# A change to a kernel

A Trainium2 kernel in raw Bass. Each change is traced through the code before it is run; then its result is given, and at the end why.

## The inputs

From the reference program:

~~~python
D_MODEL = 1024
BATCH = 1
SEQ = 256
DEPTH = 2
HEAD_DIM = 64
ATTN_SCALE = HEAD_DIM ** -0.5
ROPE_THETA = 10000.0
Q_BLOCK = 128
NEG_INF = -1e30
NORM_EPS = 1e-6
A_HEADS = D_MODEL // (4 * HEAD_DIM)
A_KV_HEADS = max(1, A_HEADS // 2)
A_WINDOW = 128
B_HEADS = D_MODEL // (4 * HEAD_DIM)
B_KV_HEADS = 1
CMP_STRIDE = 16
CMP_LEN = 2 * CMP_STRIDE
CMP_HIDDEN = 4 * HEAD_DIM
SLC_LEN = 64
SLC_TOPK = 16
NSA_WINDOW = 512
SLC_FORCED_SCORE = 1e9
C_HEAD_DIM = 128
C_HEADS = D_MODEL // (2 * C_HEAD_DIM)
CONV_WIDTH = 4
GDN_CHUNK = 64
D_FF_RAW = -(-8 * D_MODEL // 3)
D_FF = -(-D_FF_RAW // 256) * 256
A_Q = A_HEADS * HEAD_DIM
A_KV = A_KV_HEADS * HEAD_DIM
B_Q = B_HEADS * HEAD_DIM
B_KV = B_KV_HEADS * HEAD_DIM
B_GATES = 3 * B_HEADS
C_QK = C_HEADS * C_HEAD_DIM
MIX_WIDTH = A_Q + B_Q + C_QK
IN_SPLITS = (A_Q, A_KV, A_KV, B_Q, B_KV, B_KV, B_KV, B_KV, B_KV, B_KV, B_GATES, 3 * C_QK, C_QK, C_HEADS, C_HEADS)
IN_WIDTH = sum(IN_SPLITS)
N_HEADS = 16
A_HEADS_2 = 8
def setup_inputs(seed=0):
    out = dict(first_inputs(seed))
    for name, value in second_inputs(seed + 1).items():
        if name != "x":
            out[name + "_2"] = value
    return out
def setup_inputs(seed=0):
    import zlib
    import numpy as np
    out = dict(_drawn_inputs(seed))
    spreads = {}
    factors = {'attn_sinks': 5.828,
     'cmp_pe_k': 8.0,
     'cmp_pe_v': 3.861,
     'idx_k_norm_2': 3.211,
     'ffn_norm_2': 2.752,
     'conv_b_2': 2.769,
     'final_norm_2': 2.835}
    for name, (base, spread) in spreads.items():
        noise = np.random.default_rng([zlib.crc32(name.encode()), seed]).standard_normal(out[name].shape)
        drawn = base * np.exp(spread * noise) if base else spread * noise
        out[name] = jnp.asarray(drawn.astype(out[name].dtype))
    for name, factor in factors.items():
        out[name] = (out[name] * factor).astype(out[name].dtype)
    return out
~~~

## The kernel

This version passes the check below. Parts that the changes do not touch are left out, as marked.

~~~python
import concourse.bass as bass
from concourse import mybir
from contextlib import ExitStack
F32 = mybir.dt.float32
F32R = mybir.dt.float32r
ALU = mybir.AluOpType
ACT = mybir.ActivationFunctionType
AX = mybir.AxisListType
P = 128
S = 256
QT = S // P
D = 1024
KT = D // P
# ... lines 14 to 16 left out
DFF = 2816
FT = DFF // P
CH = 512
HALF = KT * CH // 2
AHEAD = 3
ADA_L = 6 * D // CH
ADA = L1 * ADA_L
ADA_FIRST = 2 * D // CH
SLOTS = 3
# ... lines 26 to 40 left out
BIAS_W = 384
# ... lines 42 to 46 left out
CN = dict(cos=(0, 256), sin=(256, 256), ident=(512, 128), rot=(640, 128), ones=(768, 128), halves=(896, 128),
# ... lines 48 to 50 left out
CNW = 2894
class Chain:
    def __init__(self, eng, sem):
        self.eng, self.sem, self.n = eng, sem, 0
    def mark(self, ins):
        self.n += 1
        ins.then_inc(self.sem, 1)
    def wait(self):
        self.eng.wait_ge(self.sem, self.n)
    def __call__(self, ins):
        self.mark(ins)
        self.wait()
def hybrid_then_mixture(nc, xT, c, vec1, vec2, consts, dist, table, ada, w_mix, w_tok, w_cmp, w_out, w_gu, w_dn,
                        even_in, even_tail, odd_in, w_o2, w_up2, w_dn2, y, bias_dram,
                        bias_wide):
    phases = {}
# ... lines 67 to 69 left out
    ada_at = []
    KINDS = dict(columns=((2, 4), (1, 2, 3, 4)), tokens=((1, 3), (2, 3)), rows=((1, 3), (2, 3)),
                 down=((1, 2), (2,)), tail=((1, 4), (2, 3, 4)), compress=((), ()))
    def phase(name, kinds, size=HALF, ada_after=()):
        ph = phases[name] = dict(n0=count["chunk"], e0=count["event"], t0=count["tile"], u0=len(halves), chunks=len(kinds),
                                 at=[], kinds=kinds, tile_event=[])
        for j, kind in enumerate(kinds):
            ends, tiles = KINDS[kind]
            e, n = count["event"], count["chunk"]
            ph["at"].append(n)
            halves.extend((n, part, size, e + end) for part, end in enumerate(ends))
            ph["tile_event"].extend(e + t for t in tiles)
            count["event"] += ends[-1] if ends else 1
            chunk_end.append(("event", count["event"]))
            count["chunk"] += 1
            if j in ada_after:
                ada_chunks(1)
        count["tile"] = ph["t0"] + len(ph["tile_event"])
        ph["u1"] = len(halves)
    def ada_chunks(n):
        for _ in range(n):
            ada_at.append(count["chunk"])
# ... lines 92 to 107 stand in the diff
    phase("up0", UP)
    phase("down0", DOWN, FT * P // 2)
    phase("odd", ["columns"] * 4 + ["tokens"] * 2)
    phase("o1", OUT)
    phase("up1", UP)
    phase("down1", DOWN, FT * P // 2)
    late = [u for l in range(L1) for u in range(phases[f"out{l}"]["u0"], phases[f"out{l}"]["u0"] + AHEAD)]
    norm_input = [None, "out0", "dn0", "out1", "dn1", None, "o0", "down0", "o1", "down1"]
    in_place = 4
    split_norms = [n for n in range(len(norm_input) - 1) if n != in_place]
    norm_end = [KT * (n + 1 - (n >= in_place)) for n in range(len(norm_input))]
    ctx = ExitStack()
    with ctx:
        def sb(name, shape):
            return ctx.enter_context(nc.sbuf_tensor(name, shape, F32))
        def sem(name):
            return ctx.enter_context(nc.semaphore(name))
        first_byte = (nc.sbuf_base + 31) // 32 * 32
        ring = sb("ring", [P, SLOTS, KT * CH])
# ... lines 127 to 130 left out
        sizes = dict(ring=4 * SLOTS * KT * CH, h=4 * KT * S, mix=4 * KT * S, lg=4 * DEPTH * NG * S)
        x = sb("x", [P, KT, S])
        v1 = sb("v1", [P, L1, V1W])
        v2 = sb("v2", [P, 2, V2W])
        cn = sb("cn", [P, CNW])
        c_in = sb("c_in", [P, KT])
        c_silu = sb("c_silu", [P, KT])
        table_sb = sb("table_sb", [33, 16])
# ... lines 139 to 160 left out
        h_lo = split_part("h_lo", "h", 0, KT, S)
        mix_lo = split_part("mix_lo", "mix", 0, KT, S)
        hi_T = split_part("hi_T", "lg", 0, KT, S)
        w_hi = split_part("w_hi", "arena", 6656, AHEAD, HALF)
        act_lo = split_part("act_lo", "arena", 0, FT, S)
        act_hi = split_part("act_hi", "arena", 12800, FT, S)
        def view(at, *shape):
            size = 1
            for n in shape:
                size *= n
            flat = arena[:, at:at + size]
            if len(shape) == 1:
                return flat
            if len(shape) == 2:
                return flat.rearrange("p (a b) -> p a b", a=shape[0])
            return flat.rearrange("p (a b c) -> p a b c", a=shape[0], b=shape[1])
# ... lines 177 to 185 left out
        act_T = view(0, FT, S)
        cv = view(FT * S, 2, 2, S)
# ... lines 188 to 207 left out
        dist_sb = view(21056, 2, BIAS_W)[0:33]
        tab_rows = view(21824, 2, BIAS_W)[0:16]
# ... lines 210 to 216 stand in the diff
        wi = view(6400, QT, 16)
        max8 = view(6432, 8)
# ... lines 219 to 224 stand in the diff
        def vec_b(l, name):
            at, n = V2[name]
            return v2[:, l, at:at + n]
        def const(name):
            at, n = CN[name]
            return cn[:, at:at + n]
        ident = const("ident")
        upper = const("upper")
        def over(ap, n):
            return ap.rearrange("p (a m) -> p a m", a=1).to_broadcast([ap.shape[0], n, ap.shape[1]])
# ... lines 235 to 240 stand in the diff
        gemm_freed = sem("gemm_freed")
        c_ready = sem("c_ready")
        x_ready = sem("x_ready")
        acc_ready = sem("acc_ready")
        mod_ready = sem("mod_ready")
        mod_read = sem("mod_read")
        sq_ready = sem("sq_ready")
        ssq_ready = sem("ssq_ready")
        std_ready = sem("std_ready")
# ... lines 250 to 257 left out
        h_ready = sem("h_ready")
# ... lines 259 to 317 left out
        dve_chain = sem("dve_chain")
# ... lines 319 to 388 left out
        def _(sp):
            sp.dma_start(c_in[:, :], c).then_inc(c_loaded, 16)
            def load(n, src, size):
                if n >= SLOTS:
                    kind, value = chunk_end[n - SLOTS]
                    sp.wait_ge(gemm_ready if kind == "event" else acc_ready, value)
                sp.dma_start(ring[:, n % SLOTS, 0:size], src).then_inc(slot_in[n % SLOTS], 16)
            def load_phase(name, src, per_chunk, size):
                ph = phases[name]
                n0, e0, chunks = ph["n0"], ph["e0"], ph["chunks"]
                turns = (chunks - SLOTS) // SLOTS if per_chunk else 0
                for j in range(min(SLOTS, chunks)):
                    load(n0 + j, src[j], size)
                if turns > 1:
                    with sp.Fori(0, turns) as i:
                        for j in range(SLOTS):
                            sp.wait_ge(gemm_ready, i * (SLOTS * per_chunk) + e0 + per_chunk * (j + 1))
                            sp.dma_start(ring[:, (n0 + j) % SLOTS, 0:size].rearrange("p (a n) -> p a n", a=1),
                                         src[bass.ds(i * SLOTS + SLOTS + j, 1)].rearrange("a p n -> p a n"))\
                                .then_inc(slot_in[(n0 + j) % SLOTS], 16)
                    done = SLOTS * (turns + 1)
                else:
                    done = min(SLOTS, chunks)
                for j in range(done, chunks):
                    load(n0 + j, src[j], size)
            full = KT * CH
            def load_ada(m):
# ... lines 416 to 428 stand in the diff
                    if j % 2 == 0:
# ... lines 430 to 449 stand in the diff
            sp.wait_ge(gemm_freed, phases["even"]["t0"])
            for a in range(2):
                skewed = bass.AP(tensor=bias_wide.tensor, offset=a * 16 * P * BIAS_W + P - 1,
                                 ap=[[BIAS_W - 1, P], [P * BIAS_W, 16], [1, S]])
                sp.dma_start(bias2[:, a, :, :], skewed).then_inc(bias_in, 16)
            for j in range(SLOTS, phases["even"]["chunks"]):
                load(phases["even"]["n0"] + j, even_in[j], full)
            load(phases["tail"]["n0"], even_tail, KT * TAILW)
            load_phase("o0", w_o2[0], 0, full)
            load_phase("up0", w_up2[0], 4, full)
            load_phase("down0", w_dn2[0], 2, FT * P)
            load_phase("odd", odd_in, 0, full)
            load_phase("o1", w_o2[1], 0, full)
            load_phase("up1", w_up2[1], 4, full)
            load_phase("down1", w_dn2[1], 2, FT * P)
            sp.wait_ge(h_ready, norm_end[-1])
            sp.dma_start(y, h[:, :, :]).then_inc(y_out, 16)
            sp.wait_ge(y_out, 16)
        @block.tensor
        def _(pe):
            def chunk_in(n):
                pe.wait_ge(slot_in[n % SLOTS], 16 * (n // SLOTS + 1))
# ... lines 472 to 479 left out
            def split_half(u, cols):
                n, part, size, _ = halves[u]
                hi = w_hi[:, u % AHEAD, 0:size].rearrange("p (k n) -> p k n", n=cols)
                lo = w_lo[:, n % SLOTS, part * size:(part + 1) * size].rearrange("p (k n) -> p k n", n=cols)
# ... lines 484 to 491 left out
            def channel_tile(out, w, col, src, k0=0, ks=KT, first=None):
                (wh, wl), (xh, xl) = w, src
                for k in range(ks):
                    if first is not None:
                        pe.wait_ge(h_ready, first + k + 1)
                    last = three(out, (wh[:, k, col:col + P], wl[:, k, col:col + P]), (xh[:, k0 + k, :], xl[:, k0 + k, :]),
                                 k0 + k == 0, k0 + k == KT - 1)
                return last
            def token_tile(out, w, lo, hi, src, qt, k0=0, ks=KT):
                (wh, wl), (xh, xl) = w, src
# ... lines 502 to 506 left out
            def columns_chunk(name, nn, j, src, first=None, after=None):
                for part in range(2):
                    u = phases[name]["u0"] + 2 * nn + part
                    half_in(u)
                    w = split_half(u, CH // 2)
                    for m in range(2):
                        t = j + 2 * part + m
                        tile_free(name, t)
                        channel_tile(bank[:, t % 4, 0:S], w, m * P, src, first=first if t == 0 else None)\
                            .then_inc(gemm_ready, 1)
                        if after:
                            after(t)
            def tokens_chunk(name, nn, j):
                for part in range(2):
                    u = phases[name]["u0"] + 2 * nn + part
                    half_in(u)
                    w = split_half(u, CH // 2)
                    for qt in range(QT):
                        if part == 0:
                            tile_free(name, j + qt)
                        last = token_tile(bank[:, (j + qt) % 4, CH // 2 * part:CH // 2 * (part + 1)], w, 0, CH // 2,
                                          (hi_T, h_lo), qt)
                        if part == 1 or qt == QT - 1:
                            last.then_inc(gemm_ready, 1)
            def norm_sums(n):
                for k in range(KT):
                    if k % 2 == 0:
                        pe.wait_ge(sq_ready, 4 * n + k // 2 + 1)
                    last = nc.tensor.matmul(bank[:, 7, 0:S], const("ones"), h[:, k, :],
                                            start=(k == 0), stop=(k == KT - 1))
                last.then_inc(ssq_ready, 1)
            def modulations(m0, m1):
                for m in range(m0, m1):
# ... lines 540 to 546 stand in the diff
                u0, u1 = stages[name]
                def scores(u):
# ... lines 549 to 578 left out
                for u in range(u0, u1):
                    if m_next and u in (u0 + 1, u0 + 2):
                        modulations(m_next + u - u0 - 1, m_next + u - u0)
# ... lines 582 to 585 left out
            def delta_net(l, m_next):
                g0 = 15 * l
                u_end = stages[f"hybrid{l}"][1]
                def group(j, srcs, done):
                    if j >= 4:
                        pe.wait_ge(gt_copied, done)
                    for i, src in enumerate(srcs):
                        last = nc.tensor.transpose(bank[:, j % 4, i * P:i * P + P], src, ident)
# ... lines 594 to 606 left out
                modulations(m_next, m_next + 1)
                pe.wait_ge(scaled, l + 1)
                lists = [[kb[:, 4 * cc + i, :] for i in range(4)] for cc in range(2)] \
                    + [[kn[:, 4 * cc + i, :] for i in range(4)] for cc in range(2)] \
# ... lines 611 to 622 stand in the diff
                        if lv:
                            pe.wait_ge(x_upd, l * 2 * LEVELS + 2 * (lv - 1) + half + 1)
# ... lines 625 to 666 left out
                    group(13 + cc, [o_n[:, GH * cc + i, :] for i in range(GH)], g0 + 13)
            def projection(name, done):
# ... lines 669 to 675 stand in the diff
                    for part in range(2):
                        pe.wait_ge(w_lo_ready, split + part)
# ... lines 678 to 684 stand in the diff
                    for j in range(SLOTS):
                        one(j, i * (2 * SLOTS) + u0 + 2 * j + 1, i * (4 * SLOTS) + t0 + 4 * j - 3)
                for j in range(SLOTS * turns, 11):
                    one(j, u0 + 2 * j + 1, t0 + 4 * j - 3)
# ... lines 689 to 696 stand in the diff
                            pe.wait_ge(hidden_ready, done - (5 if part == 0 else 0))
                        u = ph["u0"] + 2 * j + part
                        half_in(u)
                        wh, wl = split_half(u, P)
                        for k in range(FT // 2):
                            kk = FT // 2 * part + k
# ... lines 703 to 717 stand in the diff
                def rotate(j):
                    if 8 <= j < 14:
# ... lines 720 to 725 left out
                for nn in range(5):
                    if nn in (2, 4):
                        modulations(m + nn // 2 - 1, m + nn // 2)
                    columns_chunk(f"in{l}", nn, 4 * nn, (hi_T, h_lo), norm_end[n] - KT, rotate)
                tokens_chunk(f"in{l}", 5, 20)
                modulations(m + 2, m + 3)
                for qt in range(QT):
                    tile_free(f"tok{l}", qt)
                for part in range(2):
                    u = phases[f"tok{l}"]["u0"] + part
                    half_in(u)
                    for qt in range(QT):
                        last = token_tile(bank[:, (22 + qt) % 4, 0:TOKW], split_half(u, TOKW), 0, TOKW, (hi_T, h_lo), qt,
                                          KT // 2 * part, KT // 2)
                        if part == 1 or qt == QT - 1:
                            last.then_inc(gemm_ready, 1)
                pe.wait_ge(xpe_ready, 2 * (l + 1))
                for kv in range(2):
                    nn = phases[f"cmp{l}"]["n0"] + kv
                    chunk_in(nn)
                    w = ring[:, nn % SLOTS, :].rearrange("p (k n) -> p k n", k=CMP_PAIRS)
# ... lines 747 to 751 left out
                    last.then_inc(gemm_ready, 1)
# ... lines 753 to 763 left out
                pe.wait_ge(gemm_freed, phases[f"out{l}"]["t0"])
                attention(f"hybrid{l}", m + 3)
# ... lines 766 to 774 stand in the diff
            n += 1
            for l, name in enumerate(("even", "odd")):
                norm_sums(n)
                j = 0
                for nn, kind in enumerate(phases[name]["kinds"]):
# ... lines 780 to 782 left out
                    else:
                        columns_chunk(name, nn, j, (hi_T, h_lo), norm_end[n] - KT)
                        j += 4
                if l == 0:
                    tile_free("tail", 0)
                    for part in range(2):
# ... lines 789 to 791 left out
                        last = channel_tile(bank[:, 0, 0:S], w, 0, (hi_T, h_lo), KT // 2 * part, KT // 2)
                        if part == 1:
                            last.then_inc(gemm_ready, 1)
                        for qt in range(QT):
                            last = token_tile(bank[:, 1 + qt, 0:16], w, P, P + 16, (hi_T, h_lo), qt, KT // 2 * part, KT // 2)
                            if part == 1 or qt == QT - 1:
                                last.then_inc(gemm_ready, 1)
# ... lines 799 to 815 left out
                else:
                    pe.wait_ge(gemm_freed, phases["o1"]["t0"])
# ... lines 818 to 825 stand in the diff
        @block.scalar
        def _(act):
            ch = Chain(act, act_chain)
            def norm_squares(n):
                ph = phases[norm_input[n]] if norm_input[n] else None
                for j in range(4):
                    if ph:
                        each = (ph["u1"] - ph["u0"]) // 4
                        ahead = [ph["u0"] + each * j + i + AHEAD for i in range(each)]
                        for u in ahead if j < 3 else ahead[:-1]:
                            high(u)
                        act.wait_ge(gemm_freed, ph["t0"] + 2 * j + 2)
                    elif n:
                        act.wait_ge(x_ready, 2 * j + 2)
                    nc.scalar.activation(h[:, 2 * j:2 * j + 2, :], x[:, 2 * j:2 * j + 2, :], ACT.Square)\
                        .then_inc(sq_ready, 1)
                act.wait_ge(ssq_ready, n + 1)
                nc.scalar.activation(std[:, :], bank[:, 7, 0:S], ACT.Sqrt, bias=const("eps"), scale=1.0 / D)\
                    .then_inc(std_ready, 1)
                if ph:
                    high(ahead[-1])
            def norm_high(n, shift=None):
                for k in range(KT):
                    act.wait_ge(hn_ready, KT * split_norms.index(n) + k + 1)
                    if shift is None:
                        ins = nc.scalar.activation(hi_T[:, k, :], h[:, k, :], ACT.Copy)
                    else:
                        ins = nc.scalar.activation(hi_T[:, k, :], h[:, k, :], ACT.Identity, bias=shift[:, k:k + 1])
                    ins.then_inc(h_hi_ready, 1)
            def high(u, turn=None, late_now=False):
                if u >= len(halves) or (u in late and not late_now):
                    return
                n, part, size, _ = halves[u]
                slot, arrived = n % SLOTS, 16 * (n // SLOTS + 1)
                if part == 0:
                    act.wait_ge(slot_in[slot], arrived if turn is None else turn * 16 + arrived)
                if u >= AHEAD:
                    used = halves[u - AHEAD][3]
                    act.wait_ge(gemm_ready, used if turn is None else turn * (4 * SLOTS) + used)
                nc.scalar.activation(w_hi[:, u % AHEAD, 0:size], ring[:, slot, part * size:(part + 1) * size], ACT.Copy)\
# ... lines 866 to 869 left out
            def take(name, j, dst, src, func=ACT.Copy):
                act.wait_ge(gemm_ready, phases[name]["tile_event"][j])
                nc.scalar.activation(dst, src, func).then_inc(gemm_freed, 1)
# ... lines 873 to 896 left out
            def delta_net(l):
# ... lines 898 to 905 left out
                nc.scalar.activation(hi_T[:, 0:4, :], mix[:, 0:4, :], ACT.Copy).then_inc(mix_hi_ready, 1)
# ... lines 907 to 946 left out
                for cc in range(2):
# ... lines 948 to 950 left out
                    nc.scalar.activation(hi_T[:, 4:8, cs], ps, ACT.Copy).then_inc(mix_hi_ready, 1)
# ... lines 952 to 955 left out
            def hidden_high(j):
                at = slice(2 * j, 2 * j + 2) if isinstance(j, int) else bass.ds(j * 2, 2)
# ... lines 958 to 964 stand in the diff
            act.wait_ge(tab_copied, 2)
# ... lines 966 to 972 stand in the diff
                if l == 0:
                    for u in range(AHEAD):
# ... lines 975 to 994 left out
                act.wait_ge(gemm_ready, phases[f"cmp{l}"]["e0"] + 2)
# ... lines 996 to 1004 left out
                norm_squares(n + 1)
                norm_high(n + 1, mod[:, l, 24:32])
                ph = phases[f"gu{l}"]
                def gate_chunk(j, turn=None):
                    step = 0 if turn is None else turn * (4 * SLOTS)
                    chunk = j if turn is None else turn * SLOTS + j
                    for b in range(2):
                        act.wait_ge(gemm_ready, step + ph["e0"] + 4 * j + 2 * b + 1)
# ... lines 1013 to 1026 left out
            for l, name in enumerate(("even", "odd")):
# ... lines 1028 to 1077 left out
                def value_chunk(j, turn=None):
# ... lines 1079 to 1084 left out
                    for b in range(2):
                        act.wait_ge(gemm_ready, step + ph["e0"] + 4 * j + 2 * b + 2)
# ... lines 1087 to 1106 left out
        def _(dve):
            V = nc.vector
            ch = Chain(dve, dve_chain)
            def normalise(n, scale, out, sig):
                dve.wait_ge(std_ready, n + 1)
# ... lines 1112 to 1115 left out
            def norm_low(n, shift=None):
                for k in range(KT):
                    dve.wait_ge(h_hi_ready, KT * split_norms.index(n) + k + 1)
                    if shift is None:
                        ins = V.tensor_tensor(h_lo[:, k, :], h[:, k, :], hi_T[:, k, :].bitcast(F32), ALU.subtract)
                    else:
                        ins = V.scalar_tensor_tensor(out=h_lo[:, k, :], in0=h[:, k, :], scalar=shift[:, k:k + 1],
                                                     in1=hi_T[:, k, :].bitcast(F32), op0=ALU.add, op1=ALU.subtract)
                    ins.then_inc(h_ready, 1)
                if norm_input[n]:
                    low(phases[norm_input[n]]["u1"] - 1 + AHEAD)
            def low(u, turn=None, late_now=False):
                if u >= len(halves) or (u in late and not late_now):
                    return
                n, part, size, _ = halves[u]
# ... lines 1131 to 1189 left out
            def delta_net(l):
# ... lines 1191 to 1204 left out
                V.tensor_scalar(a, a, 1.0, None, ALU.add).then_inc(g_arg, 1)
# ... lines 1206 to 1229 left out
                ch.wait()
# ... lines 1231 to 1240 left out
                ch.mark(V.tensor_tensor(Dm, Dm, over(upper, NCH), ALU.mult))
                ch.mark(V.tensor_tensor(kbg, kb[:, GH:NCH], along(eg[:, GH:NCH], GD), ALU.mult))
                ch.mark(V.tensor_tensor(kd, kn[:, 0:GH], along(ekd[:, 0:GH], GD), ALU.mult))
                V.tensor_tensor(qd, qn[:, GH:NCH], along(eg[:, GH:NCH], GD), ALU.mult).then_inc(scaled, 1)
                ch.wait()
                for b in range(4):
                    dve.wait_ge(kq_ready, 4 * l + b + 1)
                    ps = bank[:, KQ_BANKS[b], :].rearrange("p (i a n) -> p i a n", i=2, a=2)
                    ch.mark(V.tensor_tensor(MT[:, 2 * b:2 * b + 2], ps[:, :, 0, :], Dm[:, 2 * b:2 * b + 2], ALU.mult))
                    ch.mark(V.tensor_tensor(QKT[:, 2 * b:2 * b + 2], ps[:, :, 1, :], Dm[:, 2 * b:2 * b + 2], ALU.mult))
                ch.wait()
# ... lines 1252 to 1273 left out
                V.tensor_reduce(out=small[:, 144:152], in_=sq_tok, op=ALU.add, axis=AX.X).then_inc(g_arg, 1)
                dve.wait_ge(g_fun, 5 * l + 5)
                ch(V.reciprocal(small[:, 152:160], small[:, 152:160]))
                for cc in range(2):
                    cs = slice(GH * cc, GH * cc + GH)
                    ps = bank[:, 4 + 2 * cc, :].rearrange("p (a n) -> p a n", a=4)
                    ch.mark(V.tensor_tensor(o_n[:, cs], ps, along(small[:, 152 + GH * cc:156 + GH * cc], GD), ALU.mult))
                ch.wait()
# ... lines 1282 to 1284 left out
                    mix_low(3 * l + cc + 2, slice(4, 8), slice(cc * P, cc * P + P))
            def residual(name, gate):
# ... lines 1287 to 1297 stand in the diff
                        dve.wait_ge(mod_read, 2)
                    dve.wait_ge(gemm_ready, ph["tile_event"][k])
                    ps = bank[:, k % 4, 0:S]
                    if gate is None:
                        ins = V.tensor_tensor(x[:, k, :], x[:, k, :], ps, ALU.add)
                    else:
                        ins = V.scalar_tensor_tensor(out=x[:, k, :], in0=ps, scalar=gate[:, k:k + 1], in1=x[:, k, :],
                                                     op0=ALU.mult, op1=ALU.add)
# ... lines 1306 to 1310 left out
            def weigh(m):
                at = ada_at[m]
                dve.wait_ge(slot_in[at % SLOTS], 16 * (at // SLOTS + 1))
# ... lines 1314 to 1320 stand in the diff
                                                 op0=ALU.mult, op1=ALU.add)
                    if k < KT - 1:
                        ch(ins)
                ins.then_inc(acc_ready, 1)
            def modulation(l, m0, m1):
                at = MOD_COL + 4 * ADA_L * l
                ch(V.tensor_tensor(mod[:, l, 4 * m0:4 * m1], bank[:, 7, at + 4 * m0:at + 4 * m1],
                                   vec(l, "ada_b")[:, 4 * m0:4 * m1], ALU.add))
            def norm_gain(l, part):
                return V.scalar_tensor_tensor(out=gain[:, l, part, :], in0=mod[:, l, 24 * part + 8:24 * part + 16],
                                              scalar=1.0, in1=vec(l, ("norm_mix", "norm_ffn")[part]),
                                              op0=ALU.add, op1=ALU.mult)
            V.memset(conv_in[:, :, 0:3], 0.0).then_inc(act_ready, 1)
            dve.wait_ge(act_ready, 1)
            dve.wait_ge(c_ready, 1)
            for m in range(ADA_FIRST):
                weigh(m)
            n = 0
            for l in range(L1):
# ... lines 1340 to 1346 stand in the diff
                    dve.wait_ge(mod_read, 1)
                normalise(n, gain[:, l, 0, :], h, hn_ready)
                norm_low(n, mod[:, l, 0:8])
                m = ADA_L * l + ADA_FIRST
                u0 = phases[f"in{l}"]["u0"]
# ... lines 1352 to 1366 stand in the diff
                    ch(V.tensor_tensor(tmp[:, 1, :], bank[:, 4 + t % 2, 0:S], const("sin"), ALU.mult))
                    V.tensor_tensor(rot[:, t, :], tmp[:, 0, :], tmp[:, 1, :], ALU.add).then_inc(rope_done, 1)
# ... lines 1369 to 1373 left out
                for kv, pe_name in enumerate(("pe_k", "pe_v")):
                    for two, rows in enumerate((LO, HI)):
                        base = raw[rows, 6 + kv, :].rearrange("p (n q a) -> p a q n", q=8, a=2)[:, two]
                        for hf in range(2):
                            last = V.tensor_tensor(
                                xpe[rows, kv, 8 * hf:8 * hf + 8, :], base[:, :, hf:hf + N_CMP],
                                along(vec(l, pe_name)[rows, 8 * hf:8 * hf + 8], N_CMP), ALU.add)
                    last.then_inc(xpe_ready, 1)
                cw = vec(l, "conv").rearrange("p (j t) -> p j t", j=4)
# ... lines 1383 to 1389 stand in the diff
                            ch.wait()
                        for t in range(4 * part, 4 * part + 4):
                            src, wt = conv_in[:, t, tap:tap + S], cw[:, tap, t:t + 1]
                            if tap == 0:
                                ins = V.tensor_scalar(conv[:, t, :], src, wt, None, ALU.mult)
                            else:
                                ins = V.scalar_tensor_tensor(out=conv[:, t, :], in0=src, scalar=wt, in1=conv[:, t, :],
                                                             op0=ALU.mult, op1=ALU.add)
                            if tap == 3 and t % 4 == 3:
                                ins.then_inc(conv_ready, 1)
                            else:
                                ch.mark(ins)
# ... lines 1402 to 1417 stand in the diff
                residual(f"out{l}", mod[:, l, 16:24])
                normalise(n + 1, gain[:, l, 1, :], h, hn_ready)
                norm_low(n + 1, mod[:, l, 24:32])
                ph = phases[f"gu{l}"]
                def gate_chunk(j, turn=None):
                    step = 0 if turn is None else turn * (4 * SLOTS)
                    tiles = 0 if turn is None else turn * (2 * SLOTS)
                    for b in range(2):
                        dve.wait_ge(sg_ready, tiles + FT * l + 2 * j + b + 1)
                        dve.wait_ge(gemm_ready, step + ph["e0"] + 4 * j + 2 * b + 2)
# ... lines 1428 to 1436 left out
                with dve.Fori(0, turns) as i:
                    for j in range(SLOTS):
# ... lines 1439 to 1446 stand in the diff
            low(phases["dn1"]["u1"] - 1 + AHEAD)
            n += 1
            for l, name in enumerate(("even", "odd")):
# ... lines 1450 to 1453 left out
                if l == 0:
# ... lines 1455 to 1459 left out
                    for i in range(QT * 4):
                        qt, g, w = i // 4, i % 4, P * (i // 4 + 1)
                        dve.wait_ge(ix_relu, i + 1)
                        for s in range(NG):
                            col = wi[:, qt, NG * g + s:NG * g + s + 1]
                            src = rel[:, i % 2, s, 0:w]
                            if g == 0 and s == 0:
                                ins = V.tensor_scalar(score[:, qt, 0:w], src, col, None, ALU.mult)
                            else:
                                ins = V.scalar_tensor_tensor(out=score[:, qt, 0:w], in0=src, scalar=col,
                                                             in1=score[:, qt, 0:w], op0=ALU.mult, op1=ALU.add)
# ... lines 1471 to 1475 left out
                        if g == 3:
                            mask = const("causal0") if qt == 0 else const("causal1")
                            ch(V.tensor_tensor(work[:, 0, 0:w], score[:, qt, 0:w], mask, ALU.add))
# ... lines 1479 to 1489 left out
                ph = phases[f"up{l}"]
                cw = vec_b(l, "conv_w").rearrange("p (j t) -> p j t", j=3)
                def value_chunk(j, turn=None):
                    step = 0 if turn is None else turn * (4 * SLOTS)
                    tiles = 0 if turn is None else turn * (2 * SLOTS)
                    for b in range(2):
                        dve.wait_ge(cv_ready, tiles + FT * l + 2 * j + b + 1)
                        for tap in (1, 0):
                            shift = 2 - tap
                            for half in range(2):
                                at = 4 * j + 2 * b + half
                                at = slice(at, at + 1) if turn is None else bass.ds(turn * (4 * SLOTS) + at, 1)
                                if tap == 0:
                                    dve.wait_ge(tap_done, step + 2 * FT * l + 4 * j + 2 * b + half + 1)
                                V.scalar_tensor_tensor(out=cv[:, b, half, shift:S], in0=bank[:, 2 * b + half, 0:S - shift],
                                                       scalar=cw[:, tap, at], in1=cv[:, b, half, shift:S],
                                                       op0=ALU.mult, op1=ALU.add)\
                                    .then_inc(tap_done if tap else gemm_freed, 1)
                        low(ph["u0"] + 2 * j + b + AHEAD, turn)
                    for b in range(2):
                        dve.wait_ge(sg_ready, tiles + FT * (L1 + l) + 2 * j + b + 1)
# ... lines 1511 to 1524 left out
            normalise(n, const("final2"), h, h_ready)
        @block.gpsimd
        def _(pool):
            ch = Chain(pool, pool_chain)
            G = nc.gpsimd
            def attention(name):
                u0, u1 = stages[name]
                for u in range(u0, u1):
                    U, b, w = units[u], u % DEPTH, units[u]["w"]
                    pool.wait_ge(rec_ready, u + 1)
                    out = lg[:, b, :, 0:w]
                    ins = G.tensor_tensor(out, out, along(rec[:, b, :], w), ALU.mult)
                    if U.get("valid") is not None:
# ... lines 1538 to 1551 stand in the diff
    import numpy as np
    f = np.float32
    i, j = np.arange(P)[:, None], np.arange(P)[None, :]
# ... lines 1555 to 1575 left out
    parts["eps"] = np.full((P, 1), EPS)
# ... lines 1577 to 1581 left out
    dist = np.zeros((33, 2, BIAS_W), f)
    seen = d >= 0
    for a in range(2):
        dist[bucket[seen], a, np.nonzero(seen)[0]] = 1.0
    dist[32, 0] = np.where(seen, 0.0, NEG)
    times = ((d <= 128) * 1 + (d % 4 == 0) + (d % 16 == 0)) * seen
    dist[32, 1] = np.where(times > 0, np.log(np.maximum(times, 1)), NEG)
    return parts, dist
def kernel(**inputs):
# ... lines 1591 to 1609 left out
    w_mix, w_tok, vec1 = [], [], []
    for l in range(L1):
        w = a["w_in"][l]
        aq, bq = w[:, 0:256].reshape(D, 4, HD), w[:, 512:768]
        first = np.concatenate([aq[:, 0], aq[:, 2], aq[:, 1], aq[:, 3], w[:, 256:384], bq, w[:, 896:960], w[:, 1024:1088],
# ... lines 1615 to 1625 left out
    vec2 = []
# ... lines 1627 to 1631 left out
    parts, dist = shape_constants()
    knorm = a["idx_k_norm_2"][0]
    parts.update(final1=cols(a["final_norm"]), final2=cols(a["final_norm_2"]),
                 knorm=np.concatenate([knorm, knorm])[:, None])
    consts = np.concatenate([np.asarray(parts[n], np.float32) for n in CN], axis=1)
    table = np.concatenate([a["rel_bias_2"].reshape(32, 4, 4)[:, :, slots].reshape(32, 16), np.ones((1, 16), np.float32)])
# ... lines 1638 to 1640 left out
    arrays = dict(
        xT=a["x"][0].T.reshape(KT, P, S).transpose(1, 0, 2), c=cols(a["c"][0]),
        vec1=np.stack(vec1, axis=1), vec2=np.stack(vec2, axis=1), consts=consts, dist=dist, table=table,
        ada=np.concatenate([chunks(a["ada_w"][l], CH) for l in range(L1)]), w_mix=np.stack(w_mix), w_tok=np.stack(w_tok),
        w_cmp=np.stack([np.stack([pack(a[n][l]) for n in ("cmp_k_w1", "cmp_v_w1")]) for l in range(L1)]),
        w_out=np.stack([halved(a["w_out"][l]) for l in range(L1)]),
# ... lines 1647 to 1662 left out
~~~

## The check

Each version is built for the chip and then run in the instruction-level simulator with its race detector on. The run must end, and the outputs must be finite and agree with the reference within bounds. A version can fail by a data race, a semaphore race, a deadlock, NaN or inf, wrong values, a read of memory that it has not written, or a refusal by the build. The simulator fills memory that was never written with NaN and refuses most reads of bytes that still belong to an earlier tile. The race detector takes semaphore waits and drains, with what follows from them, as order. Queue order serves between TensorE's matmuls and transposes, except in the row-tile case below; on another engine it does not order a compute instruction's write after an earlier compute instruction's read, whatever the distance. It also counts as data races, when nothing orders them, two engines on one PSUM bank and 32-partition quadrant, reads included; two matmuls from different row tiles of one tiling mode into one bank and quadrant; and two Pool instructions in which different Q7 cores both read or both write the same 16 partitions, the cores being counted from each operand's start partition. A wait on an engine's compute instruction covers its earlier compute instructions. Most reads of SBUF or PSUM bytes last written under another tensor's name are refused, padding included.

## Change 1, to the kernel above

~~~diff
--- before.py
+++ after.py
@@ -92,16 +92,17 @@
             count["ada"] += 1
             chunk_end.append(("sums", count["ada"]))
             count["chunk"] += 1
+    NEXT_ADA = (1, 4)
     UP, DOWN, OUT = ["columns"] * 11, ["down"] * 8, ["columns"] * 2
     ada_chunks(ADA_FIRST)
     for l in range(L1):
         phase(f"in{l}", ["columns"] * 5 + ["tokens"], ada_after=(0, 2, 4))
         phase(f"tok{l}", ["rows"], KT * TOKW // 2)
         phase(f"cmp{l}", ["compress"] * 2)
-        ada_chunks(3)
-        phase(f"out{l}", OUT, ada_after=(0, 1))
+        ada_chunks(7 if l == 0 else 5)
+        phase(f"out{l}", OUT)
         phase(f"gu{l}", UP)
-        phase(f"dn{l}", DOWN, FT * P // 2, ada_after=range(ADA_FIRST) if l == 0 else ())
+        phase(f"dn{l}", DOWN, FT * P // 2, ada_after=NEXT_ADA if l == 0 else ())
     phase("even", ["columns", "columns", "tokens"] * 2 + ["columns"] * 2)
     phase("tail", ["tail"], KT * TAILW // 2)
     phase("o0", OUT)
@@ -210,7 +211,8 @@
         rot = view(13312, 7, S)
         xpe = view(16384, 2, CMP_PAIRS * N_CMP).rearrange("p a (k n) -> p a k n", k=CMP_PAIRS)
         tmp = sg
-        acc = view(18432, 2, CH)
+        sums_early = view(18432, 2, CH)
+        sums_late = view(21056, 2, CH)
         qk2 = view(0, 25, S)
         vv2 = view(12800, QT, 1024)
         bias2 = view(14912, 2, 16, S)
@@ -219,6 +221,8 @@
         rel = mix[:, :, :].rearrange("p (a s) n -> p a s n", a=2)
         score, work, selm = h[:, 0:2, :], h[:, 2:4, :], h[:, 4:6, :]
         bank = ctx.enter_context(nc.psum_tensor("bank", [P, 8, 512], F32))
+        def acc(m):
+            return sums_early if m < ADA_FIRST or ADA_FIRST <= m % ADA_L < ADA_FIRST + 5 else sums_late
         def vec(l, name):
             at, n = V1[name]
             return v1[:, l, at:at + n]
@@ -235,6 +239,7 @@
         def along(ap, n):
             return ap.rearrange("p (m a) -> p m a", a=1).to_broadcast([ap.shape[0], ap.shape[1], n])
         consts_in = sem("consts_in")
+        tables_in = sem("tables_in")
         c_loaded = sem("c_loaded")
         slot_in = [sem(f"slot_in{s}") for s in range(SLOTS)]
         gemm_ready = sem("gemm_ready")
@@ -416,13 +421,12 @@
                 load(ada_at[m], ada[m], full)
             for l in range(L1):
                 if l == 0:
-                    for m in range(SLOTS):
+                    for dst, src in ((x[:, :, :], xT), (cn[:, :], consts), (v1[:, :, :], vec1)):
+                        sp.dma_start(dst, src).then_inc(consts_in, 16)
+                    for m in range(ADA_FIRST):
                         load_ada(m)
-                    for dst, src in ((cn[:, :], consts), (x[:, :, :], xT), (v1[:, :, :], vec1),
-                                     (v2[:, :, :], vec2), (dist_sb[:, :, :], dist), (table_sb[:, :], table)):
-                        sp.dma_start(dst, src).then_inc(consts_in, 16)
-                    for m in range(SLOTS, ADA_FIRST):
-                        load_ada(m)
+                    for dst, src in ((dist_sb[:, :, :], dist), (table_sb[:, :], table), (v2[:, :, :], vec2)):
+                        sp.dma_start(dst, src).then_inc(tables_in, 16)
                 m = ADA_L * l + ADA_FIRST
                 for j, at in enumerate(phases[f"in{l}"]["at"]):
                     load(at, w_mix[l][j], full)
@@ -430,20 +434,18 @@
                         load_ada(m + j // 2)
                 load(phases[f"tok{l}"]["n0"], w_tok[l], KT * TOKW)
                 load_phase(f"cmp{l}", w_cmp[l], 0, full)
-                for j in range(3, 6):
+                for j in range(3, 10 if l == 0 else 8):
                     load_ada(m + j)
-                for j, at in enumerate(phases[f"out{l}"]["at"]):
-                    load(at, w_out[l][j], full)
-                    load_ada(m + 6 + j)
                 if l == 0:
                     sp.wait_ge(tab_out, 16)
                     sp.dma_start(bias_wide, bass.AP(tensor=bias_dram.tensor, offset=0,
                                                     ap=[[BIAS_W, 32], [0, P], [1, BIAS_W]])).then_inc(wide_out, 16)
+                load_phase(f"out{l}", w_out[l], 0, full)
                 load_phase(f"gu{l}", w_gu[l], 4, full)
                 for j, at in enumerate(phases[f"dn{l}"]["at"]):
                     load(at, w_dn[l][j], FT * P)
-                    if l == 0 and j < ADA_FIRST:
-                        load_ada(ADA_L + j)
+                    if l == 0 and j in NEXT_ADA:
+                        load_ada(ADA_L + 2 + NEXT_ADA.index(j))
             for j in range(SLOTS):
                 load(phases["even"]["n0"] + j, even_in[j], full)
             sp.wait_ge(wide_out, 16)
@@ -540,7 +542,7 @@
                     pe.wait_ge(acc_ready, m + 1)
                     for t in range(4):
                         at = MOD_COL + 4 * m + t
-                        last = nc.tensor.matmul(bank[:, 7, at:at + 1], acc[:, m % 2, t * P:t * P + P],
+                        last = nc.tensor.matmul(bank[:, 7, at:at + 1], acc(m)[:, m % 2, t * P:t * P + P],
                                                 const("ones")[:, 0:1], start=True, stop=True)
                     last.then_inc(mod_ready, 1)
             def attention(name, m_next=None):
@@ -611,12 +613,14 @@
                     + [[qn[:, 4 * cc + i, :] for i in range(4)] for cc in range(2)] + [[qd[:, i, :] for i in range(4)]]
                 for j, srcs in enumerate(lists):
                     group(6 + j, srcs, g0 + 6 + j - 3)
+                modulations(m_next + 1, m_next + 2)
                 pe.wait_ge(gt_copied, g0 + 13)
                 for ch in range(NCH):
                     last = nc.tensor.matmul(bank[:, KQ_BANKS[ch // 2], (ch % 2) * S:(ch % 2) * S + S], knT[:, ch, :],
                                             kbqT[:, ch, :, :].rearrange("p a n -> p (a n)"), start=True, stop=True)
                     if ch % 2:
                         last.then_inc(kq_ready, 1)
+                modulations(m_next + 2, m_next + 3)
                 for lv in range(LEVELS):
                     pe.wait_ge(mb_ready, l * LEVELS + lv + 1)
                     for half in range(2):
@@ -669,7 +673,7 @@
                 pe.wait_ge(mix_ready, done)
                 for nn in range(2):
                     columns_chunk(name, nn, 4 * nn, (hi_T, mix_lo))
-            def up(name):
+            def up(name, first):
                 ph = phases[name]
                 u0, t0 = ph["u0"], ph["t0"]
                 def one(j, split, free):
@@ -678,7 +682,8 @@
                         w = split_half(u0 + 2 * j + part, CH // 2)
                         for m in range(2):
                             pe.wait_ge(gemm_freed, free + 2 * part + m)
-                            channel_tile(bank[:, 2 * part + m, 0:S], w, m * P, (hi_T, h_lo)).then_inc(gemm_ready, 1)
+                            channel_tile(bank[:, 2 * part + m, 0:S], w, m * P, (hi_T, h_lo),
+                                         first=first if (j, part, m) == (0, 0, 0) else None).then_inc(gemm_ready, 1)
                 turns = 11 // SLOTS
                 pe.wait_ge(gemm_freed, t0)
                 with pe.Fori(0, turns) as i:
@@ -689,8 +694,9 @@
             def down(name, done):
                 ph = phases[name]
                 for j in range(KT):
-                    if name == "dn0" and 1 <= j <= ADA_FIRST:
-                        modulations(ADA_L + j - 1, ADA_L + j)
+                    if name == "dn0" and j - 2 in NEXT_ADA:
+                        m = ADA_L + 2 + NEXT_ADA.index(j - 2)
+                        modulations(m, m + 1)
                     tile_free(name, j)
                     for part in range(2):
                         if j == 0:
@@ -703,15 +709,19 @@
                             last = three(bank[:, j % 4, 0:S], (wh[:, k, :], wl[:, k, :]),
                                          (act_hi[:, kk, :], act_lo[:, kk, :]), kk == 0, kk == FT - 1)
                         last.then_inc(gemm_ready, 1)
-            pe.wait_ge(consts_in, 16 * 6)
+            pe.wait_ge(consts_in, 16 * 3)
+            norm_sums(0)
+            pe.wait_ge(std_ready, 1)
             modulations(0, ADA_FIRST)
+            pe.wait_ge(tables_in, 16 * 3)
             for a in range(2):
                 last = nc.tensor.matmul(bank[0:16, a, 0:BIAS_W], table_sb[:, :], dist_sb[:, a, :], start=True, stop=True)
             last.then_inc(tab_ready, 1)
             n = 0
             for l in range(L1):
-                pe.wait_ge(mod_read, l + 1)
-                norm_sums(n)
+                if l:
+                    pe.wait_ge(mod_read, l)
+                    norm_sums(n)
                 pe.wait_ge(tab_copied, 2)
                 ph = phases[f"in{l}"]
                 m = ADA_L * l + ADA_FIRST
@@ -766,9 +776,9 @@
                 delta_net(l, m + 5)
                 projection(f"out{l}", 3 * (l + 1))
                 norm_sums(n + 1)
-                pe.wait_ge(h_ready, norm_end[n + 1])
-                up(f"gu{l}")
-                modulations(m + 6, m + 8)
+                up(f"gu{l}", norm_end[n + 1] - KT)
+                if l == 0:
+                    modulations(ADA_L, ADA_L + 2)
                 down(f"dn{l}", 11 * (l + 1))
                 n += 2
             norm_sums(n)
@@ -818,8 +828,7 @@
                 attention(name)
                 projection(f"o{l}", 3 * L1 + 2 * (l + 1))
                 norm_sums(n + 1)
-                pe.wait_ge(h_ready, norm_end[n + 1])
-                up(f"up{l}")
+                up(f"up{l}", norm_end[n + 1] - KT)
                 down(f"down{l}", 11 * (L1 + l + 1))
                 n += 2
             norm_sums(n)
@@ -958,7 +967,8 @@
                 nc.scalar.activation(act_hi[:, at, :], act_T[:, at, :], ACT.Copy).then_inc(act_hi_ready, 1)
             act.wait_ge(c_loaded, 16)
             nc.scalar.activation(c_silu[:, :], c_in[:, :], ACT.Silu).then_inc(c_ready, 1)
-            act.wait_ge(consts_in, 16 * 6)
+            act.wait_ge(consts_in, 16 * 3)
+            norm_squares(0)
             act.wait_ge(tab_ready, 1)
             for a in range(2):
                 nc.scalar.activation(tab_rows[:, a, :], bank[0:16, a, 0:BIAS_W], ACT.Copy).then_inc(tab_copied, 1)
@@ -966,7 +976,8 @@
             act.dma_start(bias_dram.rearrange("a h d -> h a d"), tab_rows[:, :, :]).then_inc(tab_out, 16)
             n = 0
             for l in range(L1):
-                norm_squares(n)
+                if l:
+                    norm_squares(n)
                 if l == 0:
                     act.wait_ge(tab_out, 16)
                 u0, name = phases[f"in{l}"]["u0"], f"in{l}"
@@ -1287,11 +1298,7 @@
                 ph = phases[name]
                 each = 2 if ph["kinds"][0] == "down" else 1
                 for k in range(KT):
-                    if name == "dn0" and k < ADA_FIRST:
-                        weigh(ADA_L + k)
-                    if name.startswith("out") and k in (2, 4):
-                        weigh(ADA_L * int(name[3:]) + ADA_FIRST + 5 + k // 2)
-                    if name == "dn0" and k == ADA_FIRST + 1:
+                    if name == "dn0" and k == KT - 1:
                         dve.wait_ge(mod_ready, ADA_L + ADA_FIRST)
                         modulation(1, 0, ADA_FIRST)
                         norm_gain(1, 0).then_inc(mod_read, 1)
@@ -1314,7 +1321,7 @@
                 if m >= 2:
                     dve.wait_ge(mod_ready, m - 1)
                 w = ring[:, at % SLOTS, :].rearrange("p (k n) -> p k n", k=KT)
-                out = acc[:, m % 2, :]
+                out = acc(m)[:, m % 2, :]
                 ch(V.tensor_scalar(out, w[:, 0, :], c_silu[:, 0:1], None, ALU.mult))
                 for k in range(1, KT):
                     ins = V.scalar_tensor_tensor(out=out, in0=w[:, k, :], scalar=c_silu[:, k:k + 1], in1=out,
@@ -1340,7 +1347,7 @@
                 if l:
                     ch(V.memset(conv_in[:, :, 0:3], 0.0))
                 if l == 0:
-                    dve.wait_ge(consts_in, 16 * 6)
+                    dve.wait_ge(consts_in, 16 * 3)
                     dve.wait_ge(mod_ready, ADA_FIRST)
                     modulation(0, 0, ADA_FIRST)
                     norm_gain(0, 0).then_inc(mod_read, 1)
@@ -1352,15 +1359,12 @@
                 if l == 0:
                     for u in range(AHEAD):
                         low(u)
-                weigh(m)
                 for i in range(3):
                     low(u0 + i + AHEAD)
                 t0 = phases[f"in{l}"]["t0"]
                 for t in range(6):
                     if t % 2 == 0:
                         low(u0 + 3 + t // 2 + AHEAD)
-                    if t == 2:
-                        weigh(m + 1)
                     dve.wait_ge(gemm_freed, t0 + t + 1)
                     dve.wait_ge(rot_ready, 6 * l + t + 1)
                     ch.mark(V.tensor_tensor(tmp[:, 0, :], raw[:, t, :], const("cos"), ALU.mult))
@@ -1383,7 +1387,6 @@
                 for part in range(3):
                     if part == 2:
                         low(u0 + 9 + AHEAD)
-                        weigh(m + 2)
                     dve.wait_ge(gemm_freed, t0 + 8 + 4 * part + 4)
                     for tap in range(4):
                         if tap:
@@ -1402,16 +1405,13 @@
                     if part < 2:
                         low(u0 + 7 + part + AHEAD)
                 low(u0 + 10 + AHEAD)
-                weigh(m + 3)
                 dve.wait_ge(gate_exp, l + 1)
                 ch(V.tensor_scalar(small[:, 0:32], small[:, 0:32], 1.0, None, ALU.add))
                 ch(V.reciprocal(small[:, 0:32], small[:, 0:32]))
-                weigh(m + 4)
                 attention(f"hybrid{l}")
-                weigh(m + 5)
                 delta_net(l)
-                dve.wait_ge(mod_ready, m + 6)
-                modulation(l, ADA_FIRST, ADA_L - 2)
+                dve.wait_ge(mod_ready, m + 8)
+                modulation(l, ADA_FIRST, ADA_L)
                 ch(norm_gain(l, 1))
                 for u in range(AHEAD):
                     low(phases[f"out{l}"]["u0"] + u, late_now=True)
@@ -1439,8 +1439,6 @@
                         gate_chunk(j, i)
                 for j in range(SLOTS * turns, 11):
                     gate_chunk(j)
-                dve.wait_ge(mod_ready, m + 8)
-                modulation(l, ADA_L - 2, ADA_L)
                 residual(f"dn{l}", mod[:, l, 40:48])
                 n += 2
             normalise(n, const("final1"), x, x_ready)
@@ -1538,14 +1536,36 @@
                         ch(ins)
                         ins = G.tensor_tensor(out, out, U["valid"], ALU.mult)
                     ins.then_inc(probs_ready, 1)
+            def weigh(m):
+                at = ada_at[m]
+                pool.wait_ge(slot_in[at % SLOTS], 16 * (at // SLOTS + 1))
+                flat = ring[:, at % SLOTS, :]
+                w = flat.rearrange("p (k n) -> p k n", k=KT)
+                for k in range(KT):
+                    ch.mark(G.tensor_scalar(w[:, k, :], w[:, k, :], c_silu[:, k:k + 1], None, ALU.mult))
+                ch.wait()
+                size = KT * CH // 2
+                while size > CH:
+                    ch(G.tensor_tensor(flat[:, 0:size], flat[:, 0:size], flat[:, size:2 * size], ALU.add))
+                    size //= 2
+                pool.wait_ge(mod_ready, max(m - 1, ADA_FIRST))
+                G.tensor_tensor(acc(m)[:, m % 2, :], flat[:, 0:CH], flat[:, CH:2 * CH], ALU.add).then_inc(acc_ready, 1)
+            pool.wait_ge(c_ready, 1)
             for l in range(L1):
+                m = ADA_L * l + ADA_FIRST
+                for j in range(5):
+                    weigh(m + j)
                 attention(f"hybrid{l}")
+                for j in range(5, 8):
+                    weigh(m + j)
                 pool.wait_ge(mt_ready, l + 1)
                 for lv in range(LEVELS):
                     if lv >= 2:
                         pool.wait_ge(x_upd, l * 2 * LEVELS + 2 * (lv - 1))
                     lm = const("levels")[:, lv * P:lv * P + P]
                     G.tensor_tensor(MbT[:, lv % 2], MT, over(lm, NCH), ALU.mult).then_inc(mb_ready, 1)
+                for j in range(8, 8 + (ADA_FIRST if l == 0 else 0)):
+                    weigh(m + j)
             for name in ("even", "odd"):
                 attention(name)
 def shape_constants():
~~~

### Trace

1. Hunks, in order.
- Schedule: `NEXT_ADA = (1, 4)`; 7 or 5 ada chunks before `out{l}`; two inside `dn0`.
- `acc` becomes `sums_early` (arena 18432) and `sums_late` (arena 21056), chosen by `acc(m)`.
- New semaphore `tables_in`.
- SP: three loads on `consts_in`, three on `tables_in`; ada loads follow the new schedule; `bias_wide` DMA precedes the `out` loads.
- PE: `modulations` reads `acc(m)`; two more calls in `delta_net`; `up` takes `first`; `down` and layer-end calls re-indexed; `norm_sums(0)` (bank 7) moved to the start.
- ACT: `norm_squares(0)` moved ahead of the table copies.
- DVE: every `weigh` from m = 4 removed; `modulation` waits changed.
- Pool: new `weigh`, in place on `ring`, incrementing `acc_ready`.

2. Constants: ADA_L = 6144/512 = 12, ADA_FIRST = 4, L1 = 2 (`dn1`). Chunks: ada 0-3 are n = 0-3; `in0` 4,6,7,9,10,12 with ada 4,5,6 at 5,8,11; `tok0` 13; `cmp0` 14,15; ada 7-13 at 16-22; `out0` 23,24; `gu0` 25-35; `dn0` from 36 with ada 14, 15 at 38, 42. Layer 1 adds 3 + 5, giving 24 ada chunks. SP loads `range(3, 10)` = ada 7-13, then `ADA_L + 2 + index` = 14, 15. Counts agree.

3. Does PE call `modulations` in order? Layer 0: 0-3; 4,5,6; attention 7,8; `delta_net(l, m + 5)` 9,10,11; after `up` 12,13; `down` j = 3, 6 gives 14, 15. Layer 1: 16-23. Pool weighs 4-8, 9-11, 12-15, 16-20, 21-23. Each index appears once, ascending.

4. `acc_ready` now has two writers. DVE gives 1-4. Pool's increment for m = 4 follows `mod_ready >= max(3, 4) = 4`, which follows PE's wait `acc_ready >= 4`. The fifth increment cannot stand in for a DVE one.

5. `consts_in` 48 and `tables_in` 48 are full counts. `v2` is read on ACT and DVE in the second half, after `gemm_ready` waits on PE, which waited `tables_in`. `table_sb`, `dist_sb` are read after `pe.wait_ge(tables_in, 16 * 3)`.

6. Bank 7 at the start. ACT's Sqrt reads `bank[:, 7, 0:S]` and increments `std_ready`; PE waits `std_ready >= 1` before `modulations(0, 4)`. DVE reads after `mod_ready >= 4`; PE's `modulations(4, 5)` comes after `h_ready` waits in the first `in0` tile, which follow DVE's `modulation` and its `mod_read` wait. The bank is handed over cleanly.

7. Bank 7 in `delta_net`. `modulations(10)` and `(11)` stand either side of the KQ matmuls, while DVE reads `bank[:, KQ_BANKS[b], :]` after `kq_ready`. If `KQ_BANKS` held 7, both a collision and an overwrite of the modulation columns would follow. The overwrite would have destroyed the columns of ada 4-9 in the earlier version as well, since DVE read them only after `delta_net`; the definition is left out. `modulations(12, 14)` after `up`: DVE's read of bank 7 precedes `residual("out0")`, and ACT's Sqrt precedes `h_ready`, both upstream of `up`. DVE's read at `k == 7` of `dn0` follows `mod_ready >= 16`; `norm_sums` waits `mod_read >= 1` and `sq_ready`, the latter behind `gemm_freed` of the last `dn0` tile, issued after that read. No conflict on printed lines.

8. `sums_late` = arena 21056..22080 covers `dist_sb` (21056..21824) and part of `tab_rows` (21824..22592), same tensor name. `acc(m)` is late for m = 9-15, 21-23. First write m = 9 waits `mod_ready >= 8`, from PE after `in0` tiles needing ACT's `high`, which follows `act.wait_ge(tab_out, 16)`. But SP's `bias_wide` DMA reads DRAM only. The tables are finished. Other views over this range, alive during `delta_net`, `gu0`, `dn0`, are left out; `act_hi` (12800 onward, at most 5632 words) ends at 18432.

9. Slot reuse of `acc`: Pool waits `mod_ready >= m - 1`, meaning `modulations(m - 2)` completed. m = 9: 8; m = 12: 11; m = 16 (early, slot 0): 15. Closed by that wait.

10. Deadlock in the ada run 16-22? Load n needs chunk n - 3 ended. 19 (ada 10) needs `acc_ready >= 8`; 20 needs 9; 21 (ada 12) needs 10; 22 needs 11; `out0` 23 needs 12; 24 needs 13 (ada 12); `gu0` 25 needs 14. Pool's weigh 9-11 precede `mt_ready`: weigh 11 needs `mod_ready >= 10`, given by `modulations(9)` at the head of `delta_net`. PE's `modulations(10)` needs weigh 10, needing `mod_ready >= 9`. Weigh 12, 13 follow the level loop and need 11, 12, both given before the levels. Weigh 14 needs 13, given after `up`; PE needs it at `dn0` j = 3. Chunk 41 (`dn0` j = 4) needs `acc_ready >= 15`; chunk 45 (j = 7) needs 16, from weigh 15 with `mod_ready >= 14`. No cycle.

11. `up(name, first)`. `one(j, ...)` runs inside `pe.Fori` with j = 0 on each turn, so the `h_ready >= first + k + 1` waits repeat, harmlessly; turns = 3, tail j = 9, 10. On turn 0 tile 0 waits for all eight k up to `norm_end[n + 1]`. The `w_lo_ready` wait ahead does not need the half produced by `high(ahead[-1])` and `low` in `norm_low`: half `u1 - 1 + AHEAD` is the third `gu` half, not the first. Fine.

12. Pool `weigh`, same-engine order. Eight `tensor_scalar` write disjoint `w[:, k, :]`, then `ch.wait()`. Folds at size 2048 and 1024 are each chained; the last add reads 0:512 and 512:1024. Sum is correct; `c_silu` is covered by `c_ready >= 1`. All operands start at partition 0, so each Q7 core keeps its own partitions. Operands are SBUF fp32, legal for Pool. `chunk_end` "sums" frees the slot on `acc_ready`, whose instruction covers the earlier writes.

13. Name rule on `ring`. `w_lo[:, n % SLOTS, ...]` is indexed as an alias of the ring. Pool reads only bytes the DMA just wrote through `ring` in full. Next writer is a DMA waiting `acc_ready`. Whether `sums_early` bytes (18432..19456) meet an aliased name: Pool writes all 512 words before PE reads.

14. Final add and `pool_chain`: the last add reads what the chained fold wrote, after its wait. The next `weigh` touches another slot after `slot_in`. The level loop's `MbT` is unrelated.

15. Removed waits. PE's `mod_read, l + 1` became `l`; covered in steps 6, 7. DVE's `mod_ready >= m + 8` moved earlier: 12 and 24, reached in `delta_net`. Removed DVE `weigh` waits on `slot_in`/`mod_ready` ordered only its own buffers. Lifetime of `sums_early` for m = 7, 8 in attention is as before; the late range exists for m = 9 onward.

16. No fault follows from printed lines. The riskiest new access is Pool's write to `sums_late` over `dist_sb`/`tab_rows`, closed by `pool.wait_ge(mod_ready, max(m - 1, ADA_FIRST))` through ACT's `tab_out` wait; residual risk lies in unprinted arena views and bank 7 use. A pass is forecast.

Verdict before the run: it passes the check (chance of passing: 62 in 100).

### Result

The version failed with a data race.

~~~text
PsumBankConflict: PSUM bank conflict (core 0): PE WRITE(bank) and the earlier DVE READ(bank) both use PSUM bank 7, partitions 0-31, and nothing orders them: the earlier instruction is DVE instruction #388 and engine PE is only synchronized with DVE instructions through #386.
Prior Instruction I-13256 : DVE TensorTensor wait:S[mod_ready]>=16 out=[dt.float32@mod_set+48:[[96, 128], [1, 16]]] in=[dt.float32@bank_set+3888:[[4096, 128], [1, 16]], dt.float32@v1_set+684:[[1336, 128], [1, 16]]] op=AluOpType.add  update:S[dve_chain]++1
Current Instruction I-3101 :  PE Matmult wait:S[sq_ready]>=9 out=[dt.float32@bank_set+3584:[[4096, 128], [1, 256]]] in=[dt.float32@h_set:[[2048, 128], [1, 256]], dt.float32@cn_set+768:[[2894, 128], [1, 128]]] start_tensor_calc=True stop_tensor_calc=False tile_size=(128, 128) tile_position=(0, 0) 
~~~

## Trying a fix

The current instruction is PE's first `norm_sums(2)` matmul into `bank[:, 7, 0:S]`, waiting `sq_ready` >= 4 * 2 + 1 = 9. The earlier one is DVE's `modulation(1, 0, ADA_FIRST)`, waiting `mod_ready` >= 16 and reading other columns of bank 7. ACT's ninth square waits only for `gemm_freed` at t0 + 2 of `dn0`, two tiles. DVE reads bank 7 at `k == KT - 1`, before freeing tile 7. Step 7 wrongly placed that square behind the last tile. `mod_read` reaches 1 in layer 0 and 2 at `norm_gain(1, 0)`. The change turned PE's threshold `l + 1` into `l`, so layer 1 waits for 1, already given. A repair can make PE wait for that read. The old threshold suffices, because `ch` in `modulation` completes before the second increment. The other printed `norm_sums` calls follow no unguarded modulation read.

~~~diff
--- before.py
+++ after.py
@@ -721,5 +721,5 @@
             for l in range(L1):
                 if l:
-                    pe.wait_ge(mod_read, l)
+                    pe.wait_ge(mod_read, l + 1)
                     norm_sums(n)
                 pe.wait_ge(tab_copied, 2)
~~~

In layer 1 PE waits for `mod_read` >= 2, which DVE gives after its bank 7 read completes. No cycle arises: DVE needs `mod_ready` >= 16, given by `modulations(15, 16)` before `dn0` tile 6, ahead of this wait in PE's queue. Layer 0 still starts with `norm_sums(0)`, as the change intended. The remaining risk is a hidden second fault in layer 1 or later, over `sums_early`, `sums_late` or left-out views; layer 0's similar pattern raised none first. Chance of passing: 84 in 100.

The patched version passed the check.

The pass confirms that waiting for 2 removes the reported conflict, and the check found no other behind it; the patched version was not run on a chip. The patch cures the fault by the earlier kernel's wait value; the change had moved the second increment from `k == ADA_FIRST + 1` to `k == KT - 1`, so that wait now ends two tiles later in `dn0`. It gives up only a start of `norm_sums(2)` before DVE's `norm_gain(1, 0)`. At l = 0 the line is skipped, so the early `norm_sums(0)` stays. No other printed place needs mending.

## Why change 1 failed

The deciding rule is in the check and in the Trainium skill page "PSUM — Partial Sum Buffer": two engines on one bank and 32-partition quadrant must be ordered, whatever the columns. Before the change `mod_read, l + 1` gave that order.

By that page an overlap on a chip raises `PSUM_COLLISION` and can corrupt the read; tile 7's matmuls likely delay PE past the read, but no wait guarantees it (not run).

The trace in hindsight. Step 7 reached the exact pair and closed it falsely: "`norm_sums` waits `mod_read >= 1` and `sq_ready`, the latter behind `gemm_freed` of the last `dn0` tile, issued after that read." It treated all `sq_ready` waits as if they preceded the first matmul. The printed loop waits per pair, `4 * n + k // 2 + 1`. Only the value 12 lies behind the last tile, and it gates k = 6, 7.

The step also never counted `mod_read`: the printed `dve.wait_ge(mod_read, 1)` and `dve.wait_ge(mod_read, 2)` show that 1 belongs to layer 0.

Step 15 ("`mod_read, l + 1` became `l`; covered in steps 6, 7") and step 16 inherited the error. The schedule and the waits recounted in steps 2, 3 and 10 hold. Step 14's "The next `weigh` touches another slot" is false from ada 4 to 5 and from 5 to 6: step 2 puts them at chunks 5, 8 and 11, all ring slot 2. The same holds in layer 1 for ada 16, 17 and 18, at chunks 47, 50 and 53. It does no harm, since the reload of that slot waits `acc_ready` and the next `weigh` waits `slot_in`.

To carry over. When a change lowers a wait value, list the semaphore's increments in order and name the one that the new value selects. Where other waits are claimed as cover, test them for the first instruction of the guarded loop, and for PSUM by bank and quadrant, not by column.
